# Hybrid layer: pooling and causal attention mixing, squared-ReLU MLP, gated embedding

A Trainium2 kernel in Tile, and a series of changes to it. Each change is traced through the code, then its result is given.

The kernel runs one layer on 512 tokens of 1024 features, with four pooling groups of 128 channels and eight attention heads of 64. Weights other than `w_pool` pass in numbered units through `raw` tiles; `split` turns each into a high part and a residue, and `three` sums three matmuls per block in PSUM. In attention, `line` holds `NEG` and the bias of each distance per head; it goes to DRAM, and `bias_tile` reads it back shifted by one element per partition into `T`. `scores` adds the bias and takes the softmax, `turn` transposes the probabilities, and `values` multiplies them with the values, while `fill` places the projections and pooling between the heads. The framework derives the semaphores from tile accesses, and each pool gives its tiles slots by tag.

## The inputs

The reference program's inputs, by name, type and shape:

~~~text
x: float32 [1, 512, 1024]
p: float32 [1, 1, 512, 256]
w_in: float32 [1, 1024, 2048]
w_pool: float32 [1, 4, 128, 128]
pool_scale: float32 [1, 512]
w_out: float32 [1, 1024, 1024]
rel_bias: float32 [32, 8]
g_mix_pre: float32 [1, 1024]
g_mix_post: float32 [1, 1024]
g_mlp_pre: float32 [1, 1024]
g_mlp_post: float32 [1, 1024]
w_up: float32 [1, 1024, 4096]
w_down: float32 [1, 4096, 1024]
w_ple_proj: float32 [1, 256, 1024]
w_ple_gate: float32 [1, 1024, 1024]
~~~

## The kernel

This version passes the check below.

~~~python
import math
from contextlib import ExitStack
import concourse.bass as bass
import concourse.tile as tile
from concourse import mybir
from concourse.masks import make_identity
from concourse._compat import with_exitstack
F32 = mybir.dt.float32
F32R = mybir.dt.float32r
AF = mybir.ActivationFunctionType
ALU = mybir.AluOpType
P = 128
NB = 32
MAX_DIST = 1024
EPS = 1e-6
NEG = -1e30
BIG = 3.0e38
UD = 1024
RAW = 3
SLOTS = 4
MORE = 2
NCH = 4
AHEAD = 5
def bucket_starts(n):
    exact = NB // 2
    starts = list(range(exact))
    for i in range(NB - exact):
        starts.append(math.ceil(exact * (MAX_DIST / exact) ** (i / (NB - exact)) - 1e-9))
    return [s for s in starts if s < n]
@with_exitstack
def hybrid_layer(ctx: ExitStack, tc: tile.TileContext, x, p, w_in, w_pool, pool_scale, w_out,
                 rel_bias, g_mix_pre, g_mix_post, g_mlp_pre, g_mlp_post, w_up, w_down,
                 w_ple_proj, w_ple_gate, out):
    nc = tc.nc
    S, D = x.shape[1], x.shape[2]
    H = rel_bias.shape[1]
    FF = w_up.shape[2]
    PW = pool_scale.shape[1]
    AW = D - PW
    DH = AW // H
    NT, ND = S // P, D // P
    NG = w_pool.shape[1]
    PLE = p.shape[3]
    NPK = PLE // P
    HALF = D // 2
    FC = FF // NCH // P
    LO, HI = slice(0, HALF), slice(HALF, D)
    x2, p2, out2 = x[0], p[0, 0], out[0]
    w_in, w_pool, w_out = w_in[0], w_pool[0], w_out[0]
    w_up, w_down = w_up[0], w_down[0]
    w_ple_proj, w_ple_gate = w_ple_proj[0], w_ple_gate[0]
    const = ctx.enter_context(tc.tile_pool(name="const", bufs=1))
    small = ctx.enter_context(tc.tile_pool(name="small", bufs=8))
    wts = ctx.enter_context(tc.tile_pool(name="wts", bufs=1))
    act = ctx.enter_context(tc.tile_pool(name="act", bufs=1))
    ps = ctx.enter_context(tc.tile_pool(name="ps", bufs=1, space=bass.MemoryType.PSUM))
    def psum(tag, bufs, shape=(P, 512)):
        return ps.tile(list(shape), F32, tag=tag, bufs=bufs, name=f"ps_{tag}")
    def one():
        return psum("one", 3)
    def four():
        return psum("four", 3)
    def f32(ap):
        return ap.bitcast(F32)
    units, groups, loaded = [], {}, {}
    def rows(group, w, k0, nk, c0, cols, order=None):
        per = UD // cols
        for k in order or range(0, nk, per):
            src = w[(k0 + k) * P:(k0 + k + per) * P, c0:c0 + cols]
            groups.setdefault(group, []).append(len(units))
            units.append((src.rearrange("(k q) c -> q k c", q=P), per, k))
    qc, kc, vc = PW, PW + AW, PW + 2 * AW
    rows("e0", w_ple_proj, 0, NPK, 0, 512)
    rows("v", w_in, 0, ND, vc, 512)
    fill = [["q1", "k1<"], ["k1>", "p3"], ["q2", "k2<"], ["k2>", "p2"], ["q3", "k3<"],
            ["k3>", "p1"], ["p0"], []]
    for name in ["q0", "k0"] + [n for n in sum(fill, []) if n[-1] != ">"]:
        base = {"q": qc, "k": kc, "p": 0}[name[0]]
        rows(name[:2], w_in, 0, ND, base + int(name[1]) * P, P)
    for hf in range(2):
        rows(f"o{hf}", w_out, 0, ND, hf * HALF, 512, (2, 4, 0, 6))
    rows("e1", w_ple_proj, 0, NPK, HALF, 512)
    for c in range(NCH):
        for f in range(FC):
            rows(f"u{c}_{f}", w_up, 0, ND, (c * FC + f) * P, P)
        for hf in range(2):
            rows(f"d{c}_{hf}", w_down, c * FC, FC, hf * HALF, 512)
    for hf in range(2):
        rows(f"s{hf}", w_ple_gate, 0, ND, hf * HALF, 512)
    by_pool = set(range(1, groups["u0_0"][0] + AHEAD + 3)) - set(groups["v"][1::2])
    def split(dst_hi, dst_lo, src, lo=None):
        nc.scalar.copy(dst_hi, src)
        return (lo or nc.vector).tensor_tensor(dst_lo, src, f32(dst_hi), op=ALU.subtract)
    free = [(wts, s) for s in range(SLOTS)]
    nxt, landed, made = [0], {}, {}
    def load():
        while free and nxt[0] < len(units):
            i = nxt[0]
            nxt[0] += 1
            pool, s = free.pop(0)
            src, n, _ = units[i]
            raw = wts.tile([P, UD], F32, tag="raw", bufs=RAW, name="raw")
            hi = pool.tile([P, UD], F32R, tag=f"wh{s}", bufs=1, name=f"wh{s}")
            lo = pool.tile([P, UD], F32R, tag=f"wl{s}", bufs=1, name=f"wl{s}")
            raw_k = raw.rearrange("q (k c) -> q k c", k=n)
            parts = 1 if i else n
            for part in range(parts):
                k = slice(part * n // parts, (part + 1) * n // parts)
                landed[i] = nc.sync.dma_start(raw_k[:, k, :], src[:, k, :]).ins
            for part in range(parts):
                c = slice(part * UD // parts, (part + 1) * UD // parts)
                made[i] = split(hi[:, c], lo[:, c], raw[:, c],
                                nc.gpsimd if i in by_pool else nc.vector).ins
            loaded[i] = [t.rearrange("q (k c) -> q k c", k=n) for t in (hi, lo)] + [(pool, s)]
    def done(u):
        free.append(loaded.pop(u)[2])
        load()
    def three(o, sh, sl, mh, ml, start, stop):
        nc.tensor.matmul(o, sh, mh, start=start, stop=False)
        nc.tensor.matmul(o, sh, ml, start=False, stop=False)
        nc.tensor.matmul(o, sl, mh, start=False, stop=stop)
    def features(group, ah, al, o, c=slice(0, None), last=True):
        (u,) = groups[group]
        wh, wl, _ = loaded[u]
        for k in range(ND):
            three(o, wh[:, k, :], wl[:, k, :], ah[:, k, c], al[:, k, c], k == 0, k == ND - 1)
        if last:
            done(u)
    def tokens(group, ah, al, ts, os, last, c=slice(0, None)):
        us = groups[group]
        for u in us:
            wh, wl, _ = loaded[u]
            _, n, k = units[u]
            for t, o in zip(ts, os):
                col = slice(t * P, (t + 1) * P)
                for j in range(n):
                    three(o, ah[:, k + j, col], al[:, k + j, col], wh[:, j, c], wl[:, j, c],
                          u == us[0] and j == 0, u == us[-1] and j == n - 1)
            if last:
                done(u)
    ident = const.tile([P, P], F32, name="ident")
    make_identity(nc, ident)
    eps = const.tile([P, 1], F32, name="eps")
    nc.vector.memset(eps, EPS)
    def table(f, after):
        t = small.tile([P, 1], F32, tag="table", bufs=2, name="table")
        nc.scalar.activation(t, after, f)
    def spread(pool, g, name):
        t = pool.tile([P, D], F32, name=name)
        src = bass.AP(tensor=g.tensor, offset=g.offset, ap=[[0, P], [1, D]])
        nc.sync.dma_start(t, src)
        return t
    isd = 1.0 / math.sqrt(D)
    def mean_square(acc, src, junk):
        nc.scalar.activation(junk, src, AF.Square, scale=isd, accum_out=acc)
    def rstd(ms, more):
        s = small.tile([P, 1], F32, name="rs_s")
        nc.scalar.activation(s, ms, AF.Sqrt, bias=more)
        v = small.tile([P, 1], F32, name="rs_v")
        nc.vector.tensor_add(v, ms, more)
        r = small.tile([P, 1], F32, name="rs_r")
        nc.vector.reciprocal(r, s)
        e = small.tile([P, 1], F32, name="rs_e")
        nc.vector.scalar_tensor_tensor(e, r, v, r, op0=ALU.mult, op1=ALU.mult)
        nc.vector.tensor_scalar(e, e, -0.5, 1.5, op0=ALU.mult, op1=ALU.add)
        o = small.tile([P, 1], F32, name="rs_o")
        nc.vector.tensor_mul(o, r, e)
        return o
    def to_features(src, dst_h, dst_l, t, b0, b1):
        for b in range(b0, b1, 4):
            tp = psum("tp", 2, (P, 4, P))
            for k in range(4):
                turned = nc.tensor.transpose(
                    tp[:, k, :], src[:, (b - b0 + k) * P:(b - b0 + k + 1) * P], ident)
            c = slice(t * P, (t + 1) * P)
            split(dst_h[:, b:b + 4, c], dst_l[:, b:b + 4, c], tp)
        return turned.ins
    keep = ctx.enter_context(tc.tile_pool(name="keep", bufs=1))
    pp = [keep.tile([P, NT, HALF], F32, name="pp0")]
    pT_h = keep.tile([P, NPK, S], F32R, name="pT_h")
    pT_l = keep.tile([P, NPK, S], F32R, name="pT_l")
    aT_h = act.tile([P, ND, S], F32R, tag="aTh", name="aT_h")
    aT_l = act.tile([P, ND, S], F32R, tag="aTl", name="aT_l")
    xt = x2.rearrange("(t q) d -> t q d", q=P)
    ypool = tc.alloc_tile_pool(name="ypool", bufs=1, side="right", reuse_waits="tile")
    Yh = ypool.tile([P, ND, S], F32R, name="Yh")
    Yl = ypool.tile([P, ND, S], F32R, name="Yl")
    begin = tc.alloc_tile_pool(name="begin", bufs=1, side="right", reuse_waits="tile")
    p_sb = begin.tile([P, NT, PLE], F32, name="p_sb")
    for k in range(NPK):
        c = slice(k * P, (k + 1) * P)
        nc.sync.dma_start(p_sb[:, :, c], p2[:, c].rearrange("(t q) c -> q t c", q=P))
    table(AF.Sqrt, eps)
    xs = [begin.tile([P, D], F32, name=f"x{t}") for t in range(NT)]
    held = free[1:]
    del free[1:]
    load()
    nc.sync.dma_start(xs[0], xt[0])
    gpre = spread(begin, g_mix_pre, "gpre")
    for k in range(NPK):
        tp = psum("tp", 2, (P, 4, P))
        for t in range(NT):
            nc.tensor.transpose(tp[:, t, :], p_sb[:, t, k * P:(k + 1) * P], ident)
        split(pT_h[:, k, :], pT_l[:, k, :], tp.rearrange("q t c -> q (t c)"))
    nc.sync.dma_start(xs[1], xt[1])
    free.extend(held)
    load()
    with tc.issue_after(landed[groups["v"][2]]):
        for t in range(2, NT):
            nc.sync.dma_start(xs[t], xt[t])
    for t in range(NT):
        ms = small.tile([P, 1], F32, name="ms")
        an = begin.tile([P, D], F32, tag="an", bufs=2, name="an")
        mean_square(ms, xs[t], an)
        r = rstd(ms, eps)
        for hf in range(2):
            c = slice(hf * HALF, (hf + 1) * HALF)
            nc.vector.scalar_tensor_tensor(an[:, c], xs[t][:, c], r, gpre[:, c],
                                           op0=ALU.mult, op1=ALU.mult)
            to_features(an[:, c], aT_h, aT_l, t, 4 * hf, 4 * hf + 4)
    def embed(hf, bank, ts):
        for t in ts:
            o = bank()
            tokens(f"e{hf}", pT_h, pT_l, [t], [o], t == NT - 1)
            (nc.scalar.copy if hf else nc.vector.tensor_copy)(pp[hf][:, t, :], o)
    embed(0, four, range(NT))
    table(AF.Exp, r)
    begin.release()
    with (tc.tile_pool(name="att", bufs=1, side="right", reuse_waits="tile") as att,
          tc.tile_pool(name="heads", bufs=1, side="right", reuse_waits="tile") as heads):
        vs = att.tile([P, NT, H, 2, DH], F32R, name="vs")
        for t in range(NT):
            o = four()
            tokens("v", aT_h, aT_l, [t], [o], t == NT - 1)
            split(vs[:, t, :, 0, :], vs[:, t, :, 1, :], o.rearrange("q (h d) -> q h d", h=H))
        W = S + P
        tab = const.tile([H, NB], F32, name="tab")
        nc.sync.dma_start(tab, rel_bias.rearrange("b h -> h b"))
        line = heads.tile([H, W], F32, name="line")
        starts = bucket_starts(S)
        with tc.issue_after(made[groups["v"][2]]):
            nc.gpsimd.memset(line[:, :P], NEG)
            for b, s0 in enumerate(starts):
                e = starts[b + 1] if b + 1 < len(starts) else S
                nc.gpsimd.tensor_copy(line[:, P + s0:P + e],
                                      tab[:, b:b + 1].to_broadcast([H, e - s0]))
        lines = tc.dram_tile([H, W], F32, name="lines")
        nc.sync.dma_start(lines, line)
        def bias_tile(h):
            t = heads.tile([P, S], F32, tag="T", bufs=2, name="T")
            off = lines.offset + h * W + 1
            nc.sync.dma_start(t, bass.AP(tensor=lines.tensor, offset=off, ap=[[1, P], [1, S]]))
            return t
        def backwards(t, n):
            return bass.AP(tensor=t.tensor, offset=t.offset + n - 1, ap=[list(t.ap[0]), [-1, n]])
        prow = const.tile([NG, P], F32, name="prow")
        nc.sync.dma_start(prow, pool_scale[0].rearrange("(g c) -> g c", c=P))
        wp = att.tile([P, NG, P], F32, tag="S3", bufs=2, name="wp")
        nc.sync.dma_start(wp, w_pool.rearrange("g c d -> c g d"))
        wph = heads.tile([P, NG, P], F32R, name="wph")
        wpl = heads.tile([P, NG, P], F32R, name="wpl")
        split(wph, wpl, wp)
        psc = const.tile([P, NG], F32, name="psc")
        tpp = psum("tp", 2)
        nc.tensor.transpose(tpp[:, :NG], prow, ident[:NG, :NG])
        nc.vector.tensor_copy(psc, tpp[:, :NG])
        PAD = 16
        cnt = const.tile([P, PAD], F32, name="cnt")
        nc.gpsimd.iota(cnt, pattern=[[1, PAD]], base=1, channel_multiplier=0,
                       allow_small_or_imprecise_dtypes=True)
        rc = const.tile([P, PAD], F32, name="rc")
        nc.vector.reciprocal(rc, cnt)
        def pool_group(g):
            w = 2 << g
            o = one()
            features(f"p{g}", aT_h, aT_l, o)
            u = heads.tile([P, PAD + S], F32, tag="pu", bufs=1, name="pu")
            nc.gpsimd.memset(u[:, :PAD], 0.0)
            nc.scalar.copy(u[:, PAD:], o)
            cur, s = u, 1
            while s < w:
                nxt = heads.tile([P, PAD + S], F32, tag="pw", bufs=2, name="pw")
                nc.gpsimd.memset(nxt[:, :PAD], 0.0)
                nc.gpsimd.tensor_tensor(nxt[:, PAD:], cur[:, PAD:], cur[:, PAD - s:PAD - s + S],
                                        op=ALU.add)
                cur, s = nxt, 2 * s
            m = w - 1
            e = small.tile([P, PAD], F32, name="edge", bufs=2)
            nc.vector.tensor_mul(e[:, :m], cur[:, PAD:PAD + m], rc[:, :m])
            nc.vector.tensor_sub(e[:, :m], e[:, :m], u[:, PAD:PAD + m])
            d = u[:, PAD:]
            nc.vector.scalar_tensor_tensor(d, cur[:, PAD:], 1.0 / w, d, op0=ALU.mult,
                                           op1=ALU.subtract)
            nc.vector.tensor_copy(d[:, :m], e[:, :m])
            dh = heads.tile([P, S], F32R, tag="dh", bufs=1, name="dh")
            dl = heads.tile([P, S], F32R, tag="dl", bufs=1, name="dl")
            split(dh, dl, d)
            return g, dh, dl
        def pool_out(g, dh, dl):
            o = one()
            three(o, wph[:, g, :], wpl[:, g, :], dh, dl, True, True)
            nc.scalar.activation(Yh[:, g, :], o, AF.Copy, scale=psc[:, g:g + 1])
            nc.vector.scalar_tensor_tensor(Yl[:, g, :], o, psc[:, g:g + 1], f32(Yh[:, g, :]),
                                           op0=ALU.mult, op1=ALU.subtract)
        scale = DH ** -0.5
        half = [slice(0, DH), slice(DH, P)]
        qs, ks, kl = {}, {}, {}
        begun = {}
        def project(name):
            j, part, name = int(name[1]), name[2:], name[:2]
            o = begun.pop(name) if part == ">" else one()
            if part == "<":
                begun[name] = o
                features(name, aT_h, aT_l, o[:, :S // 2], slice(0, S // 2), False)
                return
            c = slice(S // 2 if part else 0, S)
            features(name, aT_h, aT_l, o[:, c], c)
            if name[0] == "q":
                for i in range(2):
                    a, b = half[i], half[1 - i]
                    t = heads.tile([P, S], F32R, tag="qs", bufs=3, name="qs")
                    nc.scalar.activation(t[a], o[a], AF.Copy, scale=scale)
                    nc.vector.scalar_tensor_tensor(t[b], o[a], scale, f32(t[a]), op0=ALU.mult,
                                                   op1=ALU.subtract)
                    qs[2 * j + i] = t
            else:
                lo = heads.tile([P, S], F32R, tag="kl", bufs=2, name="kl")
                for i in range(2):
                    a, b = half[i], half[1 - i]
                    t = heads.tile([P, S], F32R, tag="ks", bufs=3, name="ks")
                    split(t[a], lo[a], o[a])
                    nc.scalar.copy(t[b], o[a])
                    ks[2 * j + i] = t
                kl[j] = lo
        def scores(h, T):
            r = half[h % 2]
            q, k, lo = qs[h], ks[h], kl[h // 2]
            probs = []
            for t in range(NT):
                w = (t + 1) * P
                wide = max(w, 2 * P)
                c = slice(t * P, (t + 1) * P)
                o = four()
                nc.tensor.matmul(o[:, :wide], q[:, c], k[:, :wide], start=True, stop=False)
                nc.tensor.matmul(o[:, :wide], q[r, c], lo[r, :wide], start=False, stop=True)
                st = small.tile([P, 4], F32, name="st", bufs=10)
                a = att.tile([P, w], F32, tag=f"S{t}", bufs=2, name="a")
                nc.vector.tensor_tensor_reduce(a, o[:, :w], backwards(T, w), -1.0, BIG,
                                               ALU.add, ALU.min, st[:, 0:1])
                nc.scalar.activation(a, a, AF.Exp, bias=st[:, 0:1], scale=-1.0,
                                     accum_out=st[:, 1:2])
                nc.vector.reciprocal(st[:, 2:3], st[:, 1:2])
                nc.vector.tensor_scalar(a, a, st[:, 2:3], None, op0=ALU.mult)
                probs.append(a)
            return probs
        STEP = S - P
        LEN = STEP * (NT - 1) + S
        def turn(probs):
            ph = att.tile([P, LEN], F32R, tag="ph", bufs=1, name="ph")
            pl = att.tile([P, LEN], F32R, tag="pl", bufs=1, name="pl")
            z = slice(STEP * (NT - 1) + S - 2 * P, STEP * (NT - 1) + S - P)
            nc.gpsimd.memset(f32(ph[:, z]), 0.0)
            nc.gpsimd.memset(f32(pl[:, z]), 0.0)
            for t in range(NT):
                tp = psum("tp", 2, (P, 4, P))
                for k in range(t + 1):
                    nc.tensor.transpose(tp[:, k, :], probs[t][:, k * P:(k + 1) * P], ident)
                dst = [bass.AP(tensor=a.tensor, offset=a.offset + t * P,
                               ap=[list(a.ap[0]), [STEP, t + 1], [1, P]]) for a in (ph, pl)]
                split(*dst, tp[:, :t + 1, :])
            return ph, pl
        pair = []
        def values(h, ph, pl):
            o = one()
            for k in range(NT):
                q0 = min(k * P, S - 2 * P)
                v = vs[:, k, h, :, :].rearrange("q a d -> q (a d)")
                c = slice(STEP * k + q0, STEP * k + S)
                nc.tensor.matmul(o[:, q0:], v, ph[:, c], start=k == 0, stop=False)
                nc.tensor.matmul(o[:, q0:], v, pl[:, c], start=False, stop=k == NT - 1)
            r, j = half[h % 2], NG + h // 2
            if h % 2 == 0:
                pair[:] = [att.tile([P, S], F32, tag="y", bufs=1, name="y")]
            y = pair[0]
            nc.scalar.copy(y[r], o[half[1]])
            nc.vector.tensor_add(y[r], y[r], o[half[0]])
            if h % 2:
                split(Yh[:, j, :], Yl[:, j, :], y)
        project("q0")
        project("k0")
        pend, pooled = None, []
        T = bias_tile(0)
        for h in range(H):
            probs = scores(h, T)
            if h + 1 < H:
                T = bias_tile(h + 1)
            before = len(pooled)
            for name in fill[h]:
                if name[0] == "p":
                    pooled.append(pool_group(int(name[1])))
                else:
                    project(name)
            if pend is not None:
                values(*pend)
            pend = (h, *turn(probs))
            for _ in range(before):
                pool_out(*pooled.pop(0))
        values(*pend)
    wmore = ctx.enter_context(tc.tile_pool(name="wmore", bufs=1, reuse_waits="tile"))
    free.extend((wmore, SLOTS + s) for s in range(MORE))
    load()
    mlp = ctx.enter_context(tc.tile_pool(name="mlp", bufs=1, reuse_waits="tile"))
    mid = tc.alloc_tile_pool(name="mid", bufs=1, reuse_waits="tile")
    h_sb = mlp.tile([P, NT, D], F32, name="h_sb")
    pp.append(mlp.tile([P, NT, HALF], F32, name="pp1"))
    gpost, gmlp = spread(mid, g_mix_post, "gpost"), spread(mid, g_mlp_pre, "gmlp")
    for t in range(NT):
        nc.sync.dma_start(h_sb[:, t, :], xt[t])
    table(AF.Sqrt, probs[NT - 1][:, 0:1])
    def junk(n):
        return mlp.tile([P, n], F32, tag="rq", bufs=4, name="junk")
    ts = list(range(NT))
    ms0 = [small.tile([P, 1], F32, name="ms0") for _ in ts]
    mg = [mid.tile([P, D], F32, name=f"mg{t}") for t in ts]
    os = [four(), four(), four(), one()]
    tokens("o0", Yh, Yl, ts, os, True)
    for t in ts:
        mean_square(ms0[t], os[t], junk(HALF))
        nc.vector.tensor_scalar(ms0[t], ms0[t], EPS, None, op0=ALU.add)
        nc.vector.tensor_mul(mg[t][:, LO], os[t], gpost[:, LO])
    mT_h = act.tile([P, ND, S], F32R, tag="aTh", name="mT_h")
    mT_l = act.tile([P, ND, S], F32R, tag="aTl", name="mT_l")
    for t in ts:
        o = four() if t else one()
        tokens("o1", Yh, Yl, [t], [o], t == NT - 1)
        with tc.high_priority():
            ms = small.tile([P, 1], F32, name="ms")
            mean_square(ms, o, junk(HALF))
            m, h = mg[t], h_sb[:, t, :]
            nc.vector.tensor_mul(m[:, HI], o, gpost[:, HI])
            r = rstd(ms, ms0[t])
            nc.vector.scalar_tensor_tensor(h, m, r, h, op0=ALU.mult, op1=ALU.add)
            ms = small.tile([P, 1], F32, name="ms")
            mean_square(ms, h, m)
            r = rstd(ms, eps)
            for hf in range(2):
                c = slice(hf * HALF, (hf + 1) * HALF)
                nc.vector.scalar_tensor_tensor(m[:, c], h[:, c], r, gmlp[:, c], op0=ALU.mult,
                                               op1=ALU.mult)
                turned = to_features(m[:, c], mT_h, mT_l, t, 4 * hf, 4 * hf + 4)
        if t == 1:
            first_half = turned
    embed(1, one, ts[:2])
    with tc.issue_after(first_half):
        embed(1, one, ts[2:])
    mid.release()
    ypool.release()
    late = ctx.enter_context(tc.tile_pool(name="late", bufs=1, side="right", reuse_waits="tile"))
    end = ctx.enter_context(tc.tile_pool(name="end", bufs=1, reuse_waits="tile"))
    facc = end.tile([P, NT, D], F32, name="facc")
    gfin = spread(end, g_mlp_post, "gfin")
    fs = [small.tile([P, 2], F32, name="fs") for _ in ts]
    def up(c, f, fh, fl, cols=slice(0, S), last=True):
        n = cols.stop - cols.start
        o = one()[:, :n]
        features(f"u{c}_{f}", mT_h, mT_l, o, cols, last)
        r = mlp.tile([P, n], F32, tag="rq", bufs=4, name="r")
        q = mlp.tile([P, n], F32, tag="rq", bufs=4, name="q")
        nc.scalar.activation(r, o, AF.Relu)
        nc.vector.tensor_mul(q, r, r)
        split(fh[:, f, cols], fl[:, f, cols], q)
    for c in range(NCH):
        if c == 1:
            table(AF.Sigmoid, facc[:, 0, 0:1])
        fh = late.tile([P, FC, S], F32R, tag="fh", bufs=1, name="fh")
        fl = late.tile([P, FC, S], F32R, tag="fl", bufs=1, name="fl")
        ahead = AHEAD if c == 0 else 0
        for f in range(ahead):
            up(c, f, fh, fl, slice(0, S // 2), False)
        for f in range(FC):
            up(c, f, fh, fl, slice(S // 2 if f < ahead else 0, S))
        for hf in range(2):
            cc = slice(hf * HALF, (hf + 1) * HALF)
            if c < NCH - 1:
                os = [four(), four(), four(), one()]
                tokens(f"d{c}_{hf}", fh, fl, ts, os, True)
                for t in ts:
                    if c == 0:
                        nc.scalar.copy(facc[:, t, cc], os[t])
                    else:
                        nc.vector.tensor_add(facc[:, t, cc], facc[:, t, cc], os[t])
                continue
            if hf == 0:
                hT_h = act.tile([P, ND, S], F32R, tag="aTh", name="hT_h")
                hT_l = act.tile([P, ND, S], F32R, tag="aTl", name="hT_l")
            for t in ts:
                o = four()
                tokens(f"d{c}_{hf}", fh, fl, [t], [o], t == NT - 1)
                with tc.high_priority():
                    d, h = facc[:, t, :], h_sb[:, t, :]
                    nc.vector.tensor_add(d[:, cc], d[:, cc], o)
                    mean_square(fs[t][:, hf:hf + 1], d[:, cc], junk(HALF))
                    nc.vector.tensor_mul(d[:, cc], d[:, cc], gfin[:, cc])
                    if hf == 0:
                        nc.vector.tensor_scalar(fs[t][:, 0:1], fs[t][:, 0:1], EPS, None, op0=ALU.add)
                        continue
                    r = rstd(fs[t][:, 1:2], fs[t][:, 0:1])
                    for b in range(2):
                        bb = slice(b * HALF, (b + 1) * HALF)
                        nc.vector.scalar_tensor_tensor(h[:, bb], d[:, bb], r, h[:, bb],
                                                       op0=ALU.mult, op1=ALU.add)
                        to_features(h[:, bb], hT_h, hT_l, t, 4 * b, 4 * b + 4)
    ot = out2.rearrange("(t q) d -> t q d", q=P)
    for hf in range(2):
        for t in ts:
            tail = hf == 1 and t == NT - 1
            for c0, n in ((0, HALF // 2), (HALF // 2, HALF // 2)) if tail else ((0, HALF),):
                cc = slice(hf * HALF + c0, hf * HALF + c0 + n)
                o = four()[:, :n]
                tokens(f"s{hf}", hT_h, hT_l, [t], [o], t == NT - 1 and c0 + n == HALF,
                       slice(c0, c0 + n))
                g = mlp.tile([P, n], F32, tag="rq", bufs=4, name="g")
                nc.scalar.activation(g, o, AF.Sigmoid)
                nc.vector.tensor_mul(g, g, pp[hf][:, t, c0:c0 + n])
                nc.vector.tensor_add(g, g, h_sb[:, t, cc])
                nc.sync.dma_start(ot[t][:, cc], g)
_INS = ['x', 'p', 'w_in', 'w_pool', 'pool_scale', 'w_out', 'rel_bias', 'g_mix_pre', 'g_mix_post',
        'g_mlp_pre', 'g_mlp_post', 'w_up', 'w_down', 'w_ple_proj', 'w_ple_gate']
_OUTS = [((1, 512, 1024), 'float32')]
def kernel(**inputs):
    import numpy as _np
    import concourse.bacc as _bacc
    import concourse.tile as _tile
    from concourse import mybir as _mybir
    from concourse.bass_utils import run_bass_kernel_spmd as _run
    nc = _bacc.Bacc("TRN2", target_bir_lowering=False, num_devices=1)
    arrays, args = {}, []
    for name in _INS:
        a = _np.ascontiguousarray(inputs[name])
        arrays[f"in_{name}_dram"] = a
        args.append(nc.dram_tensor(f"in_{name}_dram", a.shape, _mybir.dt.from_np(a.dtype), kind="ExternalInput").ap())
    for i, (shape, dtype) in enumerate(_OUTS):
        dt = _mybir.dt.from_np(_np.dtype(dtype))
        args.append(nc.dram_tensor(f"out_{i}_dram", shape, dt, kind="ExternalOutput").ap())
    with _tile.TileContext(nc, schedule_with_timeline_sim=True) as tc:
        hybrid_layer(tc, *args)
    r = _run(nc, [arrays], core_ids=[0])
    got = tuple(r.results[0][f"out_{i}_dram"] for i in range(len(_OUTS)))
    return got[0]
~~~

## The check

Each version is built for the chip and then run in the instruction-level simulator with its race detector on. The run must end, and the outputs must be finite and agree with the reference within bounds. A version can fail by a data race (a PSUM bank conflict among them), a semaphore race, a deadlock, NaN or inf, wrong values, a read of memory that it has not written, or a refusal by the build. The simulator fills memory that was never written with NaN and refuses most reads of bytes that still belong to an earlier tile. Tile gives a tile its slot at its first write; tiles of one tag take their slots in the order in which the code first writes them, while other ready work may be reordered; a deadlock over slots is found when the kernel is built.

## Change 1, to the kernel above

~~~diff
--- before.py
+++ after.py
@@ -87,7 +87,7 @@
             rows(f"d{c}_{hf}", w_down, c * FC, FC, hf * HALF, 512)
     for hf in range(2):
         rows(f"s{hf}", w_ple_gate, 0, ND, hf * HALF, 512)
-    by_pool = set(range(1, groups["u0_0"][0] + AHEAD + 3)) - set(groups["v"][1::2])
+    by_pool = set(range(groups["q0"][0], groups["o0"][0]))
     def split(dst_hi, dst_lo, src, lo=None):
         nc.scalar.copy(dst_hi, src)
         return (lo or nc.vector).tensor_tensor(dst_lo, src, f32(dst_hi), op=ALU.subtract)
@@ -106,15 +106,18 @@
             parts = 1 if i else n
             for part in range(parts):
                 k = slice(part * n // parts, (part + 1) * n // parts)
-                landed[i] = nc.sync.dma_start(raw_k[:, k, :], src[:, k, :]).ins
+                queue = nc.sync if i or part else nc.scalar
+                landed[i] = queue.dma_start(raw_k[:, k, :], src[:, k, :]).ins
             for part in range(parts):
                 c = slice(part * UD // parts, (part + 1) * UD // parts)
                 made[i] = split(hi[:, c], lo[:, c], raw[:, c],
                                 nc.gpsimd if i in by_pool else nc.vector).ins
             loaded[i] = [t.rearrange("q (k c) -> q k c", k=n) for t in (hi, lo)] + [(pool, s)]
+    hold = [False]
     def done(u):
         free.append(loaded.pop(u)[2])
-        load()
+        if not hold[0]:
+            load()
     def three(o, sh, sl, mh, ml, start, stop):
         nc.tensor.matmul(o, sh, mh, start=start, stop=False)
         nc.tensor.matmul(o, sh, ml, start=False, stop=False)
~~~

The change gives `nc.gpsimd` only the residue subtractions of the units from `q0` up to `o0`, issues the first part of unit 0's load from `nc.scalar`, and adds a `hold` flag in `done`. Two things are to be checked: whether the writes of `line` remain correctly ordered with `made[groups["v"][2]]` as their `issue_after` anchor, and whether each `split` of unit 0 waits for its own part of `raw`.

The `v` units come before `groups["q0"][0]`, the smallest member of the new `by_pool`, so `made[groups["v"][2]]` is now a vector instruction. `tc.issue_after` adds edges only for traced instructions on the anchor's engine, and its block holds `nc.gpsimd` work alone, so it adds none. What orders `line` is data. Each `tensor_copy` reads `tab` after its load, the `memset` and the copies write disjoint columns, and `nc.sync.dma_start(lines, line)` reads all 640 columns and so waits for every writer. The anchor only shaped issue order.

Unit 0 has `n` = 2. Part 0 brings columns 0 to 511 of `raw` in from `nc.scalar`, part 1 columns 512 to 1023 from `nc.sync`. The second loop splits the same two ranges: each `nc.scalar.copy` waits for the DMA that wrote its range, and the vector subtraction waits for that copy. Nothing needs an order between the two queues.

`hold = [False]` keeps `if not hold[0]` true, so `done` still calls `load()`.

Verdict: it passes the check.

Result: the version passed the check.

## Change 2, to the kernel above

~~~diff
--- before.py
+++ after.py
@@ -239,20 +239,17 @@
         line = heads.tile([H, W], F32, name="line")
         starts = bucket_starts(S)
         with tc.issue_after(made[groups["v"][2]]):
-            nc.gpsimd.memset(line[:, :P], NEG)
             for b, s0 in enumerate(starts):
                 e = starts[b + 1] if b + 1 < len(starts) else S
-                nc.gpsimd.tensor_copy(line[:, P + s0:P + e],
-                                      tab[:, b:b + 1].to_broadcast([H, e - s0]))
+                nc.gpsimd.tensor_copy(line[:, S - e:S - s0], tab[:, b:b + 1].to_broadcast([H, e - s0]))
+            nc.gpsimd.memset(line[:, S:], NEG)
         lines = tc.dram_tile([H, W], F32, name="lines")
         nc.sync.dma_start(lines, line)
         def bias_tile(h):
             t = heads.tile([P, S], F32, tag="T", bufs=2, name="T")
-            off = lines.offset + h * W + 1
-            nc.sync.dma_start(t, bass.AP(tensor=lines.tensor, offset=off, ap=[[1, P], [1, S]]))
+            off = lines.offset + h * W + P - 1
+            nc.sync.dma_start(t, bass.AP(tensor=lines.tensor, offset=off, ap=[[-1, P], [1, S]]))
             return t
-        def backwards(t, n):
-            return bass.AP(tensor=t.tensor, offset=t.offset + n - 1, ap=[list(t.ap[0]), [-1, n]])
         prow = const.tile([NG, P], F32, name="prow")
         nc.sync.dma_start(prow, pool_scale[0].rearrange("(g c) -> g c", c=P))
         wp = att.tile([P, NG, P], F32, tag="S3", bufs=2, name="wp")
@@ -345,7 +342,8 @@
                 nc.tensor.matmul(o[:, :wide], q[r, c], lo[r, :wide], start=False, stop=True)
                 st = small.tile([P, 4], F32, name="st", bufs=10)
                 a = att.tile([P, w], F32, tag=f"S{t}", bufs=2, name="a")
-                nc.vector.tensor_tensor_reduce(a, o[:, :w], backwards(T, w), -1.0, BIG,
+                lag = S - w
+                nc.vector.tensor_tensor_reduce(a, o[:, :w], T[:, lag:lag + w], -1.0, BIG,
                                                ALU.add, ALU.min, st[:, 0:1])
                 nc.scalar.activation(a, a, AF.Exp, bias=st[:, 0:1], scale=-1.0,
                                      accum_out=st[:, 1:2])
~~~

The change stores `line` in reversed order with the `NEG` stretch last, loads `T` with a partition step of -1, and reads it forwards from column `lag`. Two things are to be checked: whether the access pattern in `bias_tile` is legal and stays inside head `h`'s row of `lines`, and whether `T[:, lag:lag + w]` gives every query and key the bias of their distance, or `NEG` for later keys.

In `bias_tile`, partition q starts at index `P - 1` - q of head `h`'s row, so the starts run from 127 down to 0. Each partition takes 512 elements, which puts the largest index at 127 + 511 = 638. `W` is 640, so the read stays inside the row. The pattern itself is `ap=[[-1, P], [1, S]]`: dim 0 has 128 entries and walks DRAM with a step of -1. The compiler takes a backward step through DRAM in a later dim only, so this DMA cannot be compiled.

The pairing of biases is sound. Distance d is stored at `line` index 511 - d, and `NEG` fills 512 to 639. For query 128t + q and key c, `lag` is 512 - 128(t + 1), and `T[:, lag:lag + w]` reaches index 127 - q + `lag` + c = 511 - (128t + q - c). Earlier keys meet their bias and later keys meet `NEG`.

Every head calls `bias_tile`, so the kernel stops at the build, on the source pattern of this `dma_start`.

Verdict: the build refuses it.

Result: the version was refused by the build.

~~~text
ValueError: I-581: neuron-cc cannot compile the DMA traced at kernel.py:251. Its source access pattern on lines_485 is [[-1, 128], [1, 512]] ([step, count] in elements, after Bass reshaped it to match the other side), starting at element 127. Dim 0 has a step of -1, and only a later dim may step backwards through DRAM. Issue one DMA for each step of dim 0, or copy in forward order and reorder afterwards (a matmul with a flipped identity reverses the partitions of finite values).
  line 545, in kernel: r = _run(nc, [arrays], core_ids=[0])
~~~

## Change 3, to the kernel above

~~~diff
--- before.py
+++ after.py
@@ -20,6 +20,8 @@
 SLOTS = 4
 MORE = 2
 NCH = 4
+LINE = 512
+FILL_LEFT, FILL_RIGHT = 64, 480
 AHEAD = 5
 def bucket_starts(n):
     exact = NB // 2
@@ -50,6 +52,9 @@
     w_up, w_down = w_up[0], w_down[0]
     w_ple_proj, w_ple_gate = w_ple_proj[0], w_ple_gate[0]
     const = ctx.enter_context(tc.tile_pool(name="const", bufs=1))
+    const.tile([P, FILL_LEFT // 4], F32, name="fill_left")
+    right = ctx.enter_context(tc.tile_pool(name="right", bufs=1, side="right"))
+    right.tile([P, FILL_RIGHT // 4], F32, name="fill_right")
     small = ctx.enter_context(tc.tile_pool(name="small", bufs=8))
     wts = ctx.enter_context(tc.tile_pool(name="wts", bufs=1))
     act = ctx.enter_context(tc.tile_pool(name="act", bufs=1))
@@ -265,6 +270,7 @@
         nc.tensor.transpose(tpp[:, :NG], prow, ident[:NG, :NG])
         nc.vector.tensor_copy(psc, tpp[:, :NG])
         PAD = 16
+        ROOM = -(-(PAD + S) * 4 // LINE) * LINE // 4
         cnt = const.tile([P, PAD], F32, name="cnt")
         nc.gpsimd.iota(cnt, pattern=[[1, PAD]], base=1, channel_multiplier=0,
                        allow_small_or_imprecise_dtypes=True)
@@ -274,22 +280,22 @@
             w = 2 << g
             o = one()
             features(f"p{g}", aT_h, aT_l, o)
-            u = heads.tile([P, PAD + S], F32, tag="pu", bufs=1, name="pu")
+            u = heads.tile([P, ROOM], F32, tag="pu", bufs=1, name="pu")
             nc.gpsimd.memset(u[:, :PAD], 0.0)
-            nc.scalar.copy(u[:, PAD:], o)
+            nc.scalar.copy(u[:, PAD:PAD + S], o)
             cur, s = u, 1
             while s < w:
-                nxt = heads.tile([P, PAD + S], F32, tag="pw", bufs=2, name="pw")
+                nxt = heads.tile([P, ROOM], F32, tag="pw", bufs=2, name="pw")
                 nc.gpsimd.memset(nxt[:, :PAD], 0.0)
-                nc.gpsimd.tensor_tensor(nxt[:, PAD:], cur[:, PAD:], cur[:, PAD - s:PAD - s + S],
-                                        op=ALU.add)
+                nc.gpsimd.tensor_tensor(nxt[:, PAD:PAD + S], cur[:, PAD:PAD + S],
+                                        cur[:, PAD - s:PAD - s + S], op=ALU.add)
                 cur, s = nxt, 2 * s
             m = w - 1
             e = small.tile([P, PAD], F32, name="edge", bufs=2)
             nc.vector.tensor_mul(e[:, :m], cur[:, PAD:PAD + m], rc[:, :m])
             nc.vector.tensor_sub(e[:, :m], e[:, :m], u[:, PAD:PAD + m])
-            d = u[:, PAD:]
-            nc.vector.scalar_tensor_tensor(d, cur[:, PAD:], 1.0 / w, d, op0=ALU.mult,
+            d = u[:, PAD:PAD + S]
+            nc.vector.scalar_tensor_tensor(d, cur[:, PAD:PAD + S], 1.0 / w, d, op0=ALU.mult,
                                            op1=ALU.subtract)
             nc.vector.tensor_copy(d[:, :m], e[:, :m])
             dh = heads.tile([P, S], F32R, tag="dh", bufs=1, name="dh")
@@ -304,7 +310,10 @@
                                            op0=ALU.mult, op1=ALU.subtract)
         scale = DH ** -0.5
         half = [slice(0, DH), slice(DH, P)]
-        qs, ks, kl = {}, {}, {}
+        qs, ks = {}, {}
+        lows = [heads.tile([P, S], F32R, name=f"kl{i}") for i in range(2)]
+        for i in range(2):
+            nc.gpsimd.memset(f32(lows[i][half[1 - i]]), 0.0)
         begun = {}
         def project(name):
             j, part, name = int(name[1]), name[2:], name[:2]
@@ -331,10 +340,8 @@
                     split(t[a], lo[a], o[a])
                     nc.scalar.copy(t[b], o[a])
                     ks[2 * j + i] = t
-                kl[j] = lo
         def scores(h, T):
-            r = half[h % 2]
-            q, k, lo = qs[h], ks[h], kl[h // 2]
+            q, k, lo = qs[h], ks[h], lows[h % 2]
             probs = []
             for t in range(NT):
                 w = (t + 1) * P
@@ -342,7 +349,7 @@
                 c = slice(t * P, (t + 1) * P)
                 o = four()
                 nc.tensor.matmul(o[:, :wide], q[:, c], k[:, :wide], start=True, stop=False)
-                nc.tensor.matmul(o[:, :wide], q[r, c], lo[r, :wide], start=False, stop=True)
+                nc.tensor.matmul(o[:, :wide], q[:, c], lo[:, :wide], start=False, stop=True)
                 st = small.tile([P, 4], F32, name="st", bufs=10)
                 a = att.tile([P, w], F32, tag=f"S{t}", bufs=2, name="a")
                 nc.vector.tensor_tensor_reduce(a, o[:, :w], backwards(T, w), -1.0, BIG,
~~~

The change adds filler tiles, widens the `pu` and `pw` tiles to `ROOM`, and makes the second matmul in `scores` run over all partitions of two zero-padded tiles, `lows`. Two things are to be checked: whether every partition of `lows[h % 2]` that `scores` reads holds head `h`'s key residue or zero, and whether all reads of `u` and `cur` stay within the written `PAD + S` columns.

The `memset` clears `lows[i][half[1 - i]]`, 64 of 128 partitions. `project` still opens `lo = heads.tile([P, S], F32R, tag="kl", bufs=2, name="kl")` and puts the residue there, while `scores` reads `lows[h % 2]`. Its other 64 partitions are read unwritten, a fault of the run. The second place holds: `u` and `nxt` are written in columns 0 to 527, and reads span 8 to 527.

The build comes before the run. `heads` now needs, per partition, 2,560 bytes for `line`, 4,096 each for `T`, `wph` with `wpl`, `dh` with `dl`, the rotating `kl` and `lows`, 6,144 each for `qs` and `ks`, 2,560 for `pu` and 5,120 for `pw` (`ROOM` is 640): 43,008.

Beside it live `const` 1,408, `small` 2,560, `wts` 45,056, `act` 32,768, `keep` 16,384, `right` 480, `ypool` 32,768 and `att` 41,984: 173,408. The Trainium skill's page "SBUF — State Buffer" gives about 208 KiB, 212,992 bytes, which leaves about 39,584. The pool cannot be placed.

Verdict: the build refuses it.

Result: the version was refused by the build.

~~~text
ValueError: Not enough space for pool "heads" with 42 kb per partition, max_allocated=0 in MemoryType.SB. There was 38.5 kb per partition left
  Pool allocated at kernel.py:235
  line 553, in kernel: hybrid_layer(tc, *args)
~~~

## Change 4, to the kernel above

~~~diff
--- before.py
+++ after.py
@@ -20,6 +20,8 @@
 SLOTS = 4
 MORE = 2
 NCH = 4
+LINE = 512
+FILL_LEFT, FILL_RIGHT = 64, 480
 AHEAD = 5
 def bucket_starts(n):
     exact = NB // 2
@@ -50,6 +52,9 @@
     w_up, w_down = w_up[0], w_down[0]
     w_ple_proj, w_ple_gate = w_ple_proj[0], w_ple_gate[0]
     const = ctx.enter_context(tc.tile_pool(name="const", bufs=1))
+    const.tile([P, FILL_LEFT // 4], F32, name="fill_left")
+    right = ctx.enter_context(tc.tile_pool(name="right", bufs=1, side="right"))
+    right.tile([P, FILL_RIGHT // 4], F32, name="fill_right")
     small = ctx.enter_context(tc.tile_pool(name="small", bufs=8))
     wts = ctx.enter_context(tc.tile_pool(name="wts", bufs=1))
     act = ctx.enter_context(tc.tile_pool(name="act", bufs=1))
@@ -265,6 +270,7 @@
         nc.tensor.transpose(tpp[:, :NG], prow, ident[:NG, :NG])
         nc.vector.tensor_copy(psc, tpp[:, :NG])
         PAD = 16
+        ROOM = -(-(PAD + S) * 4 // LINE) * LINE // 4
         cnt = const.tile([P, PAD], F32, name="cnt")
         nc.gpsimd.iota(cnt, pattern=[[1, PAD]], base=1, channel_multiplier=0,
                        allow_small_or_imprecise_dtypes=True)
@@ -288,8 +294,8 @@
             e = small.tile([P, PAD], F32, name="edge", bufs=2)
             nc.vector.tensor_mul(e[:, :m], cur[:, PAD:PAD + m], rc[:, :m])
             nc.vector.tensor_sub(e[:, :m], e[:, :m], u[:, PAD:PAD + m])
-            d = u[:, PAD:]
-            nc.vector.scalar_tensor_tensor(d, cur[:, PAD:], 1.0 / w, d, op0=ALU.mult,
+            d = u[:, PAD:PAD + S]
+            nc.vector.scalar_tensor_tensor(d, cur[:, PAD:PAD + S], 1.0 / w, d, op0=ALU.mult,
                                            op1=ALU.subtract)
             nc.vector.tensor_copy(d[:, :m], e[:, :m])
             dh = heads.tile([P, S], F32R, tag="dh", bufs=1, name="dh")
@@ -304,7 +310,10 @@
                                            op0=ALU.mult, op1=ALU.subtract)
         scale = DH ** -0.5
         half = [slice(0, DH), slice(DH, P)]
-        qs, ks, kl = {}, {}, {}
+        qs, ks = {}, {}
+        lows = [heads.tile([P, S], F32R, name=f"kl{i}") for i in range(2)]
+        for i in range(2):
+            nc.gpsimd.memset(f32(lows[i][half[1 - i]]), 0.0)
         begun = {}
         def project(name):
             j, part, name = int(name[1]), name[2:], name[:2]
@@ -324,17 +333,15 @@
                                                    op1=ALU.subtract)
                     qs[2 * j + i] = t
             else:
-                lo = heads.tile([P, S], F32R, tag="kl", bufs=2, name="kl")
                 for i in range(2):
+                    lo = lows[i]
                     a, b = half[i], half[1 - i]
                     t = heads.tile([P, S], F32R, tag="ks", bufs=3, name="ks")
                     split(t[a], lo[a], o[a])
                     nc.scalar.copy(t[b], o[a])
                     ks[2 * j + i] = t
-                kl[j] = lo
         def scores(h, T):
-            r = half[h % 2]
-            q, k, lo = qs[h], ks[h], kl[h // 2]
+            q, k, lo = qs[h], ks[h], lows[h % 2]
             probs = []
             for t in range(NT):
                 w = (t + 1) * P
@@ -342,7 +349,7 @@
                 c = slice(t * P, (t + 1) * P)
                 o = four()
                 nc.tensor.matmul(o[:, :wide], q[:, c], k[:, :wide], start=True, stop=False)
-                nc.tensor.matmul(o[:, :wide], q[r, c], lo[r, :wide], start=False, stop=True)
+                nc.tensor.matmul(o[:, :wide], q[:, c], lo[:, :wide], start=False, stop=True)
                 st = small.tile([P, 4], F32, name="st", bufs=10)
                 a = att.tile([P, w], F32, tag=f"S{t}", bufs=2, name="a")
                 nc.vector.tensor_tensor_reduce(a, o[:, :w], backwards(T, w), -1.0, BIG,
~~~

The change adds two filler tiles and replaces the rotating `kl` tiles by two lasting, half-zeroed `lows` tiles, which the second matmul in `scores` reads over all partitions. Two things are to be checked: whether `lows[h % 2]` still holds head `h`'s key residue when `scores` reads it, and whether the half cleared by `memset` stays zero, so that the other half of `q` contributes nothing.

`project("k0")` writes heads 0 and 1 into `lows[0][half[0]]` and `lows[1][half[1]]`. `scores(0, T)` reads the first; "k1<" in `fill[0]` returns before any `split`. `scores` for head 1 reads the second before `fill[1]` reaches "k1>", which writes heads 2 and 3. "k2>" in `fill[3]` and "k3>" in `fill[5]` keep this spacing, so both heads of a pair are read before the next pair overwrites, and the derived write-after-read waits enforce that order.

`split(t[a], lo[a], o[a])` writes `lows[i]` only on `a = half[i]`, while the `memset` cleared `half[1 - i]`; the two never overlap. `qs` is written on both halves, `t[a]` and `t[b]`, so its values are finite, and zero times them adds nothing. The sum over 128 partitions equals the former sum over 64.

`heads` still holds two such 2,048-byte tiles and needs 37,568 bytes. The other live pools take 173,408 with the 544 filler bytes; the total of 210,976 fits about 208 KiB.

Verdict: it passes the check.

Result: the version passed the check.

## Change 5, to the kernel above

~~~diff
--- before.py
+++ after.py
@@ -345,7 +345,8 @@
                 nc.tensor.matmul(o[:, :wide], q[r, c], lo[r, :wide], start=False, stop=True)
                 st = small.tile([P, 4], F32, name="st", bufs=10)
                 a = att.tile([P, w], F32, tag=f"S{t}", bufs=2, name="a")
-                nc.vector.tensor_tensor_reduce(a, o[:, :w], backwards(T, w), -1.0, BIG,
+                lag = S - w
+                nc.vector.tensor_tensor_reduce(a, o[:, :w], T[:, lag:lag + w], -1.0, BIG,
                                                ALU.add, ALU.min, st[:, 0:1])
                 nc.scalar.activation(a, a, AF.Exp, bias=st[:, 0:1], scale=-1.0,
                                      accum_out=st[:, 1:2])
~~~

The change replaces the reversed view of `T` in `scores` by the forward slice `T[:, lag:lag + w]` and leaves `line` and `bias_tile` as they were. Two things are to be checked: whether the slice pairs each query and key with the bias of their distance and puts `NEG` on later keys alone, and whether it stays inside the columns of `T` that the load in `bias_tile` writes.

`line` holds `NEG` at indices 0 to 127 and the bias of distance d at 128 + d. `bias_tile` starts at `lines.offset + h * W + 1` with partition step 1, so `T[q, j]` is `line[1 + q + j]`. For query 128t + q and key c the entry wanted is `line[128 + 128t + q - c]`: the index must fall as c grows. The new slice gives `line[1 + q + lag + c]`, which rises with c.

In the first query tile, t = 0, `w` is 128 and `lag` is 384. The indices start at 385, far above 127, so no key meets `NEG`. Query 0 should see key 0 alone with distance 0; it sees 128 keys with the biases of distances 257 to 384. In the last tile, `lag` is 0, and `NEG` falls on keys up to 126 - q, which are the earliest ones.

The second place holds: `lag + w` is 512, the width that the load writes, and the largest `line` index is 639. All reads are of written data, so the run ends with finite outputs in which attention has lost its causal mask.

Verdict: it gives wrong values.

Result: the version gave wrong values.

~~~text
output 0 (1, 512, 1024): relative error 1.086e-01 (under 2e-2 is asked for); farthest at (0, 0, 766): -510.3159484863281 for 344.55517578125
~~~

## Change 6, on top of change 4

~~~diff
--- before.py
+++ after.py
@@ -52,9 +52,6 @@
     w_up, w_down = w_up[0], w_down[0]
     w_ple_proj, w_ple_gate = w_ple_proj[0], w_ple_gate[0]
     const = ctx.enter_context(tc.tile_pool(name="const", bufs=1))
-    const.tile([P, FILL_LEFT // 4], F32, name="fill_left")
-    right = ctx.enter_context(tc.tile_pool(name="right", bufs=1, side="right"))
-    right.tile([P, FILL_RIGHT // 4], F32, name="fill_right")
     small = ctx.enter_context(tc.tile_pool(name="small", bufs=8))
     wts = ctx.enter_context(tc.tile_pool(name="wts", bufs=1))
     act = ctx.enter_context(tc.tile_pool(name="act", bufs=1))
@@ -280,15 +277,15 @@
             w = 2 << g
             o = one()
             features(f"p{g}", aT_h, aT_l, o)
-            u = heads.tile([P, PAD + S], F32, tag="pu", bufs=1, name="pu")
+            u = heads.tile([P, ROOM], F32, tag="pu", bufs=1, name="pu")
             nc.gpsimd.memset(u[:, :PAD], 0.0)
-            nc.scalar.copy(u[:, PAD:], o)
+            nc.scalar.copy(u[:, PAD:PAD + S], o)
             cur, s = u, 1
             while s < w:
-                nxt = heads.tile([P, PAD + S], F32, tag="pw", bufs=2, name="pw")
+                nxt = heads.tile([P, ROOM], F32, tag="pw", bufs=2, name="pw")
                 nc.gpsimd.memset(nxt[:, :PAD], 0.0)
-                nc.gpsimd.tensor_tensor(nxt[:, PAD:], cur[:, PAD:], cur[:, PAD - s:PAD - s + S],
-                                        op=ALU.add)
+                nc.gpsimd.tensor_tensor(nxt[:, PAD:PAD + S], cur[:, PAD:PAD + S],
+                                        cur[:, PAD - s:PAD - s + S], op=ALU.add)
                 cur, s = nxt, 2 * s
             m = w - 1
             e = small.tile([P, PAD], F32, name="edge", bufs=2)
~~~

The change removes the filler tiles and the `right` pool, and allocates the `pu` and `pw` tiles at `ROOM` columns while slicing their accesses to `PAD + S`. Two things are to be checked: whether every read of `u`, `cur` and `nxt` stays within columns already written, and whether the larger tiles in `heads` still fit beside the other pools alive at the same time.

`ROOM` is 640, and columns 528 to 639 of `pu` and `pw` are left unwritten. In `u`, the `memset` writes columns 0 to 15 and `nc.scalar.copy(u[:, PAD:PAD + S], o)` writes 16 to 527; `nxt` gets the same two ranges. The additions read `cur[:, PAD:PAD + S]`, columns 16 to 527, and `cur[:, PAD - s:PAD - s + S]` with `s` of 1, 2, 4 or 8, which starts at column 8 or above and ends below 528. The edge work reads `PAD:PAD + m` with `m` at most 15, and `d` is `u[:, PAD:PAD + S]`. Every read lies in written columns.

Per partition, `heads` holds `line` 2,560 bytes, `T`, `wph` with `wpl`, `dh` with `dl`, and `lows` 4,096 each, `qs` and `ks` 6,144 each, `pu` 2,560 and `pw` 5,120: 38,912. Without fillers the live neighbours are `const` 1,344, `small` 2,560, `wts` 45,056, `act` 32,768, `keep` 16,384, `ypool` 32,768 and `att` 41,984: 172,864. The total of 211,776 stays below the limit of about 212,800 bytes.

Verdict: it passes the check.

Result: the version passed the check.

## Change 7, to the kernel above

~~~diff
--- before.py
+++ after.py
@@ -239,20 +239,21 @@
         line = heads.tile([H, W], F32, name="line")
         starts = bucket_starts(S)
         with tc.issue_after(made[groups["v"][2]]):
-            nc.gpsimd.memset(line[:, :P], NEG)
             for b, s0 in enumerate(starts):
                 e = starts[b + 1] if b + 1 < len(starts) else S
-                nc.gpsimd.tensor_copy(line[:, P + s0:P + e],
-                                      tab[:, b:b + 1].to_broadcast([H, e - s0]))
-        lines = tc.dram_tile([H, W], F32, name="lines")
-        nc.sync.dma_start(lines, line)
+                nc.gpsimd.tensor_copy(line[:, S - e:S - s0], tab[:, b:b + 1].to_broadcast([H, e - s0]))
+            nc.gpsimd.memset(line[:, S:], NEG)
+        lines = []
+        for h in range(0, H, 2):
+            rep = tc.dram_tile([2, P, W], F32, name=f"lines{h}")
+            nc.sync.dma_start(rep, line[h:h + 2, None, :].to_broadcast([2, P, W]))
+            lines.append(rep)
         def bias_tile(h):
             t = heads.tile([P, S], F32, tag="T", bufs=2, name="T")
-            off = lines.offset + h * W + 1
-            nc.sync.dma_start(t, bass.AP(tensor=lines.tensor, offset=off, ap=[[1, P], [1, S]]))
+            rep = lines[h // 2]
+            off = rep.offset + (h % 2) * P * W + P - 1
+            nc.sync.dma_start(t, bass.AP(tensor=rep.tensor, offset=off, ap=[[W - 1, P], [1, S]]))
             return t
-        def backwards(t, n):
-            return bass.AP(tensor=t.tensor, offset=t.offset + n - 1, ap=[list(t.ap[0]), [-1, n]])
         prow = const.tile([NG, P], F32, name="prow")
         nc.sync.dma_start(prow, pool_scale[0].rearrange("(g c) -> g c", c=P))
         wp = att.tile([P, NG, P], F32, tag="S3", bufs=2, name="wp")
@@ -345,7 +346,8 @@
                 nc.tensor.matmul(o[:, :wide], q[r, c], lo[r, :wide], start=False, stop=True)
                 st = small.tile([P, 4], F32, name="st", bufs=10)
                 a = att.tile([P, w], F32, tag=f"S{t}", bufs=2, name="a")
-                nc.vector.tensor_tensor_reduce(a, o[:, :w], backwards(T, w), -1.0, BIG,
+                lag = S - w
+                nc.vector.tensor_tensor_reduce(a, o[:, :w], T[:, lag:lag + w], -1.0, BIG,
                                                ALU.add, ALU.min, st[:, 0:1])
                 nc.scalar.activation(a, a, AF.Exp, bias=st[:, 0:1], scale=-1.0,
                                      accum_out=st[:, 1:2])
~~~

The change reverses `line`, writes `P` copies of each head's row to DRAM tiles, and loads `T` with a partition step of `W - 1` for forward reading from column `lag`. Two things are to be checked: whether the read in `bias_tile` stays in copy `q` of the right head and follows the write of `rep`, and whether `T[:, lag:lag + w]` matches every query and key distance.

`rep` has shape `[2, P, W]`, so copy q of a head starts at (`h` % 2) · `P` · `W` + q · `W`. The read starts at `(h % 2) * P * W + P - 1` and steps `W - 1` per partition, which puts partition q at index 127 - q of copy q. With 512 columns the index spans 0 to 638, inside the 640 of that copy, and `lines[h // 2]` selects the pair holding head `h`. The Trainium skill's page "DMA: Bandwidth & Descriptors" says a DMA that reads what another wrote must wait for its completion semaphore. Both DMAs name `rep`, so that wait is derived. The broadcast repeats only its source.

`line[:, S - e:S - s0]` stores distance d at index 511 - d; the buckets cover 0 to 511, and the `memset` fills 512 to 639. For query 128t + q and key c, `lag` is 512 - 128(t + 1), so the entry read is 127 - q + `lag` + c = 511 - (128t + q - c). Earlier keys get the bias of their distance. Later ones, down to distance -127, reach 512 to 638, all `NEG`.

Verdict: it passes the check.

Result: the version passed the check.

## Change 8, to the kernel above

~~~diff
--- before.py
+++ after.py
@@ -239,11 +239,10 @@
         line = heads.tile([H, W], F32, name="line")
         starts = bucket_starts(S)
         with tc.issue_after(made[groups["v"][2]]):
-            nc.gpsimd.memset(line[:, :P], NEG)
             for b, s0 in enumerate(starts):
                 e = starts[b + 1] if b + 1 < len(starts) else S
-                nc.gpsimd.tensor_copy(line[:, P + s0:P + e],
-                                      tab[:, b:b + 1].to_broadcast([H, e - s0]))
+                nc.gpsimd.tensor_copy(line[:, S - e:S - s0], tab[:, b:b + 1].to_broadcast([H, e - s0]))
+            nc.gpsimd.memset(line[:, S:], NEG)
         lines = tc.dram_tile([H, W], F32, name="lines")
         nc.sync.dma_start(lines, line)
         def bias_tile(h):
@@ -345,7 +344,8 @@
                 nc.tensor.matmul(o[:, :wide], q[r, c], lo[r, :wide], start=False, stop=True)
                 st = small.tile([P, 4], F32, name="st", bufs=10)
                 a = att.tile([P, w], F32, tag=f"S{t}", bufs=2, name="a")
-                nc.vector.tensor_tensor_reduce(a, o[:, :w], backwards(T, w), -1.0, BIG,
+                lag = S - w
+                nc.vector.tensor_tensor_reduce(a, o[:, :w], T[:, lag:lag + w], -1.0, BIG,
                                                ALU.add, ALU.min, st[:, 0:1])
                 nc.scalar.activation(a, a, AF.Exp, bias=st[:, 0:1], scale=-1.0,
                                      accum_out=st[:, 1:2])
~~~

The change stores `line` in reversed order with the `NEG` stretch last and reads `T` forwards from column `lag`, keeping the offset and partition step in `bias_tile`. Two things are to be checked: whether the `line` index reached in `T` moves with the query partition as the reversed order requires, and whether the `NEG` entries in `T[:, lag:lag + w]` fall exactly on keys later than the query.

The new writes put distance d at `line` index 511 - d and `NEG` at 512 to 639. `bias_tile` keeps `off = lines.offset + h * W + 1` with partition step 1, so `T[q, j]` is `line[1 + q + j]`. For query 128t + q and key c the index wanted is 511 - 128t - q + c, which falls by one per partition. With `lag` = 512 - 128(t + 1), the slice reaches 385 - 128t + q + c, which rises by one. The two differ by 2q - 126 and meet only at q = 63.

The mask is displaced with it: `NEG` starts at key 128t + 127 - q instead of key 128t + q + 1. In the first query tile, query 0 should see key 0 alone, yet keys 0 to 126 escape `NEG`, with biases of distances 126 down to 0. Query 127 should see all 128 keys, yet its indices are 512 to 639, so every one meets `NEG`, its own key included.

No index passes 639 and every column of `T` is written, so the run ends with finite values, but queries below partition 63 attend to later tokens and those above lose earlier ones.

Verdict: it gives wrong values.

Result: the version gave wrong values.

~~~text
output 0 (1, 512, 1024): relative error 1.096e-01 (under 2e-2 is asked for); farthest at (0, 0, 646): 411.97259521484375 for -486.4689025878906
~~~
